# A change to a kernel

A Trainium2 kernel in raw Bass. Each change is traced through the code before it is run; then its result is given, and at the end why.

## The inputs

From the reference program:

~~~python
D_MODEL = 1024
BATCH = 1
SEQ = 256
DEPTH = 1
GRID_W = 64
CTX_LEN = 256
NORM_EPS = 1e-6
ROPE_BASE = 10000.0
MASK_VALUE = -1e30
DA_HEADS = 4
DA_HEAD_DIM = 64
Q_BLOCK = 128
WA_HEADS = 8
WA_KV_HEADS = 2
WA_GROUP = WA_HEADS // WA_KV_HEADS
WA_HEAD_DIM = 64
WINDOW = 128
BAND_BLOCK = WINDOW
QA_COLS = DA_HEADS * 2 * DA_HEAD_DIM
KA_COLS = DA_HEADS * 2 * DA_HEAD_DIM
VA_COLS = DA_HEADS * 2 * DA_HEAD_DIM
QB_COLS = WA_HEADS * WA_HEAD_DIM
KB_COLS = WA_KV_HEADS * WA_HEAD_DIM
VB_COLS = WA_KV_HEADS * WA_HEAD_DIM
IN_COLS = QA_COLS + KA_COLS + VA_COLS + QB_COLS + KB_COLS + VB_COLS
SPLIT_POINTS = [QA_COLS, QA_COLS + KA_COLS, QA_COLS + KA_COLS + VA_COLS,
                QA_COLS + KA_COLS + VA_COLS + QB_COLS,
                QA_COLS + KA_COLS + VA_COLS + QB_COLS + KB_COLS]
DA_OUT = DA_HEADS * 2 * DA_HEAD_DIM
WA_OUT = WA_HEADS * WA_HEAD_DIM
MIX_WIDTH = DA_OUT + WA_OUT
N_EXPERTS = 32
TOP_K = 4
D_EXPERT = 1024
SWIGLU_LIMIT = 7.0
MOBA_HEADS = 8
def setup_inputs(seed=0):
    out = dict(first_inputs(seed))
    for name, value in second_inputs(seed + 1).items():
        if name != "x":
            out[name + "_2"] = value
    return out
def setup_inputs(seed=0):
    import zlib
    import numpy as np
    out = dict(_drawn_inputs(seed))
    spreads = {}
    factors = {'norm1_g': 2.961,
     'lam_k1': 8.0,
     'lam_q2': 8.0,
     'sink': 64.0,
     'b_router': 3.815,
     'b_gate_up': 8.0,
     'b_down': 22.104,
     'norm_mem_2': 3.091,
     'ffn_conv_b_2': 3.446,
     'subln_g': 3.0,
     'swa_sinks_2': 4.478}
    for name, (base, spread) in spreads.items():
        noise = np.random.default_rng([zlib.crc32(name.encode()), seed]).standard_normal(out[name].shape)
        drawn = base * np.exp(spread * noise) if base else spread * noise
        out[name] = __import__('jax').numpy.asarray(drawn.astype(out[name].dtype))
    for name, factor in factors.items():
        out[name] = (out[name] * factor).astype(out[name].dtype)
    return out
~~~

## The kernel

This version passes the check below. Parts that the changes do not touch are left out, as marked.

~~~python
from contextlib import ExitStack
import numpy as np
import concourse.bass as bass
from concourse import mybir
F32 = mybir.dt.float32
I32 = mybir.dt.int32
U32 = mybir.dt.uint32
ALU = mybir.AluOpType
ACT = mybir.ActivationFunctionType
AX = mybir.AxisListType
P = 128
D = 1024
KC = D // P
T = 256
TT = T // P
GRID_W = 64
EPS = 1e-6
HD = 64
QK_SCALE = HD ** -0.5
MEM_SCALE = P ** -0.5
MASKED = -1e30
LAM_INIT = 0.2
N_EXPERTS = 32
TOP_K = 4
SLOTS = 64
ROUNDS_MORE = T // SLOTS - 1
D_EXPERT = 1024
FFN = 2816
FC = FFN // P
SWIGLU_LIMIT = 7.0
SWIGLU_ALPHA = 1.702
NUM_BUCKETS = 32
RING = 6
SLOT = 4096
UNITS_EXPERT = 6
SMALL = [("ident", 128), ("tri", 128), ("cos", T), ("sin", T), ("wmask", 2 * P), ("iota_slot", 128),
# ... lines 37 to 40 left out
SMALL_AT = {}
SMALL_N = 0
# ... lines 43 to 45 left out
AT_X = 0
AT_HX = 2048
AT_YT = 6144
AT_QA, AT_KA, AT_QB, AT_KB, AT_VA, AT_VB = 8192, 9216, 11264, 12288, 13312, 15360
AT_CS, AT_ROW = 15872, 16128
AT_SQ, AT_R, AT_SH, AT_T1 = 16384, 17408, 17920, 18432
AT_E, AT_MEM, AT_PT = 18944, 20992, 23040
AT_BUCKET, AT_BROW = 18944, 23552
AT_HX2, AT_HX2TM = 2048, 4096
AT_XG, AT_SGT, AT_S, AT_SG, AT_SEL = 6144, 7168, 7424, 7680, 7936
AT_KME, AT_VME, AT_BIAS, AT_BGU, AT_BDN = 8192, 9216, 10240, 13312, 15360
AT_G, AT_LIN, AT_SIGM, AT_U, AT_A, AT_AT, AT_Y = 16384, 16896, 17408, 17920, 18432, 18944, 19456
AT_PICK, AT_GT, AT_LAM = 19968, 20224, 23040
AT_SQ2 = 24320
AT_H, AT_QMB, AT_KMB = 2048, 6144, 7168
AT_VMB, AT_VSW, AT_KSW, AT_QSW, AT_QME = 13312, 14336, 14592, 15104, 16128
AT_S2, AT_E2, AT_P2, AT_PT2, AT_OMB = 17152, 18176, 19200, 20224, 21248
AT_OSW, AT_OME = 6144, 7168
AT_GMB, AT_GSW, AT_GME = 4096, 22272, 10240
AT_MERGED, AT_MIX, AT_SQ3 = 13312, 15360, 17408
AT_FT, AT_UB, AT_GELU, AT_SQ4 = 4096, 9728, 11776, 12288
ARENA = 25088
def build(nc, io, out):
    ctx = ExitStack()
    with ctx:
        def sb(name, shape, dt=F32):
            return ctx.enter_context(nc.sbuf_tensor(name, shape, dt))
        def sem(name):
            return ctx.enter_context(nc.semaphore(name))
        ring = sb("ring", [P, RING, SLOT])
        small = sb("small", [P, SMALL_N])
        arena = sb("arena", [P, ARENA])
# ... lines 78 to 105 left out
        ps = ctx.enter_context(nc.psum_tensor("ps", [P, 8, 512], F32))
        bias_rows = nc.dram_tensor("bias_rows", [16, 512], F32)
        def col(name):
            at, width = SMALL_AT[name]
            return small[:, at:at + width]
        def buf(at, *shape):
            n = 1
            for s in shape:
                n *= s
            v = arena[:, at:at + n]
            if len(shape) == 2:
                return v.rearrange("p (a b) -> p a b", a=shape[0])
            if len(shape) == 3:
                return v.rearrange("p (a b c) -> p a b c", a=shape[0], b=shape[1])
            return v
        def slot(u, a):
            return ring[:, u % RING, :].rearrange("p (a n) -> p a n", a=a)
# ... lines 123 to 149 left out
        h, k_me, v_me = buf(AT_H, KC, T), buf(AT_KME, 4, T), buf(AT_VME, TT, 512)
# ... lines 151 to 176 left out
        proj_mm, proj_dve, proj_act = sem("proj_mm"), sem("proj_dve"), sem("proj_act")
        sc_mm, max_set, exp_set, p_set = sem("sc_mm"), sem("max_set"), sem("exp_set"), sem("p_set")
# ... lines 179 to 191 left out
        kv_mm, kv_act = sem("kv_mm"), sem("kv_act")
# ... lines 193 to 200 left out
            def __init__(self, pre):
                self.gather_mm, self.x_ready = sem(pre + "gather_mm"), sem(pre + "x_ready")
                self.s_ready, self.sel_ready = sem(pre + "s_ready"), sem(pre + "sel_ready")
                self.sg_ready, self.h_free = sem(pre + "sg_ready"), sem(pre + "h_free")
                self.g_ready, self.sig_ready = sem(pre + "g_ready"), sem(pre + "sig_ready")
                self.u_ready, self.a_ready = sem(pre + "u_ready"), sem(pre + "a_ready")
                self.at_mm, self.at_ready = sem(pre + "at_mm"), sem(pre + "at_ready")
                self.sgt_mm, self.sgt_ready = sem(pre + "sgt_mm"), sem(pre + "sgt_ready")
                self.y_ready, self.round_done = sem(pre + "y_ready"), sem(pre + "round_done")
                self.shifted = sem(pre + "shifted")
        MAIN, MORE = MoeSems("m_"), MoeSems("f_")
        more_full = [sem(f"more_full{i}") for i in range(RING)]
        MAIN.units, MAIN.units0, MAIN.full, MAIN.full0 = moe_units, 0, slot_full, lambda u: filled(u)
        MORE.units, MORE.units0, MORE.full, MORE.full0 = more_units, 1, more_full, lambda u: 16
        def blocks(w, c0, width):
            return w.rearrange("(k p) n -> p k n", p=P)[:, :, c0:c0 + width]
        def rows(w, k0, nk):
            return w.rearrange("(k p) n -> p k n", p=P)[:, k0:k0 + nk, :]
        w_mod, w_in, w_out = io["w_mod"][0], io["w_in"][0], io["w_out"][0]
        w_in2, w_kv, w_out2 = io["w_in_2"][0], io["w_mem_kv_2"][0], io["w_out_2"][0]
        w_up, w_down2 = io["w_ffn_up_2"][0], io["w_ffn_down_2"][0]
        w_gu, w_dn = io["w_gate_up"][0], io["w_down"][0]
        first = [blocks(w_mod, 512 * u, 512) for u in range(4)]
        U_IN = len(first)
        first += [blocks(w_in, 512 * u, 512) for u in range(4)] + [blocks(w_in, 2048, 256)]
        U_MOD2 = len(first)
        first += [blocks(w_mod, 512 * u, 512) for u in range(4, 12)]
        U_OUT = len(first)
        first += [blocks(w_out, 512 * u, 512) for u in range(2)]
        U_KV = len(first)
        first += [blocks(w_kv, 512 * u, 512) for u in range(2)]
        U_MOE = len(first)
        U_C = U_MOE + UNITS_EXPERT * N_EXPERTS
        V_IN = U_C
        second = [blocks(w_in2, 512 * u, 512) for u in range(4)] + [blocks(w_in2, 2048, 256)]
        second += [blocks(w_in2, 2304 + 512 * u, 512) for u in range(7)]
        V_BR = U_C + len(second)
        second += [rows(io[n][0], 0, 4) for n in ("w_branch_moba_2", "w_branch_swa_2", "w_branch_mem_2")]
        V_OUT = U_C + len(second)
        second += [blocks(w_out2, 512 * u, 512) for u in range(2)]
        V_UP = U_C + len(second)
        second += [blocks(w_up, 512 * u, 512) for u in range(FC // 2)]
        V_DN = U_C + len(second)
        second += [rows(w_down2, 4 * u, min(4, FC - 4 * u)) for u in range((FC + 3) // 4)]
        def unit_dst(u, src):
            n = 1
            for s in src.shape[1:]:
                n *= s
            return ring[:, u % RING, 0:n].rearrange("p (k n) -> p k n", k=src.shape[1])
        def filled(u):
            return 16 * (u // RING + 1)
        JOBS = ([("qa", 0), ("qa", 1)] + [("ka", i) for i in range(4)] + [("va", i) for i in range(4)]
                + [("qb", 0), ("qb", 1), ("kb", 0), ("kb", 1), ("vb", 0)])
        ROPED = [i for i, (n, _) in enumerate(JOBS) if n[0] in "qk"]
        COPIED = [i for i, (n, _) in enumerate(JOBS) if n[0] in "kv"]
        EARLY = 10
        def upto(jobs, n):
            return sum(j <= n for j in jobs)
        N_DA, N_AT = 8, 16
        def step_a(a):
            return (a // 4, a % 4) if a < N_DA else ((a - N_DA) % 2, (a - N_DA) // 2)
        def p_upto(a):
            return a + 1 if a < N_DA else N_DA + 2 * (a - N_DA + 1)
        TURNS = []
# ... lines 265 to 268 left out
                    TURNS.append(("p", a - 1, 1))
            if a in (7, 11):
                TURNS.append(("y", a // 8, 0))
        def turn(kind, a, c=0):
            return TURNS.index((kind, a, c))
        ADA_STEP = 5
        def ada_at(a):
            return 4 + a - ADA_STEP if ADA_STEP <= a < ADA_STEP + 8 else None
        C_JOBS = ([("qmb", 0), ("qmb", 1), ("kmb", 0), ("kmb", 1),
                   ("vmb", 0), ("vmb", 1), ("qsw", 0), ("qsw", 1), ("ksw", 0), ("vsw", 0), ("qme", 0), ("qme", 1)]
                  + [("gate", i) for i in range(12)])
        C_EARLY, N_C = 6, 24
        def c_filler(a):
            return C_EARLY + a if a < 14 else (C_EARLY + a - 2 if 16 <= a < 20 else None)
        def step_c(a):
            kind, j, qt = a // 8, a % 8 // 2, a % 2
            return kind, j, qt, (T if kind == 2 else P * (qt + 1)), (1 if kind == 2 else 2)
        NORM1, NORM_MEM, NORM2, NORM_FINAL, NORM_PRE, NORM_POST, NORM_FFN, NORM_LAST = range(8)
        def chain(engine, done):
            count = [0]
            def link(ins):
                count[0] += 1
                ins.then_inc(done, 1)
                engine.wait_ge(done, count[0])
            return link
        block = ctx.enter_context(nc.Block())
        freed = [(ada_mm, n + 1) for n in range(4)]
        freed += [(proj_mm, 2), (proj_mm, 6), (proj_mm, 10), (proj_mm, 12), (proj_mm, 15)]
        freed += [(ada_mm, n + 1) for n in range(4, 12)] + [(out_mm, 2), (out_mm, 4)]
        freed += [(kv_mm, 2), (kv_mm, 4)]
        freed += [(moe_units, n + 1) for n in range(UNITS_EXPERT * N_EXPERTS)]
        freed += [(c_mm, 2 * n + 2) for n in range(12)]
        freed += [(br_mm, 4 * n + 4) for n in range(3)] + [(mix_mm, 2), (mix_mm, 4)]
        freed += [(up_mm, 2 * n + 2) for n in range(FC // 2)] + [(dn_mm, n + 1) for n in range((FC + 3) // 4)]
        @block.sync
        def _(sp):
            def load(u, dst, src):
                if u >= RING:
                    sp.wait_ge(*freed[u - RING])
                sp.dma_start(dst, src).then_inc(slot_full[u % RING], 16)
            gu_rows = w_gu.rearrange("e (k p) n -> e p k n", p=P)
            dn_rows = w_dn.rearrange("e (k p) n -> e p k n", p=P)
            def expert_unit(e, q):
                if q < 4:
                    return slot(U_MOE + q, 2), gu_rows[e, :, 2 * q:2 * q + 2, :]
                return slot(U_MOE + q, 4), dn_rows[e, :, 4 * (q - 4):4 * (q - 4) + 4, :]
# ... lines 315 to 341 left out
        def bias_loads(engine, group, landed):
            for qt in range(TT):
                keys, at = P * (qt + 1), P * qt
                for quad in range(4):
                    q_last = P * qt + 32 * quad + 31
                    src = bass.AP(bias_rows, 512 * 8 * group + T - 1 - q_last, [[1, 32], [512, 8], [1, keys]])
                    engine.dma_start(bias[32 * quad:32 * quad + 32, :, at:at + keys], src).then_inc(landed, 16)
        BIAS_LOADS = 4 * TT
        @block.gpsimd
        def _(pool):
            nc.gpsimd.memset(ones[:], 1.0).then_inc(ones_set, 1)
            nc.gpsimd.memset(cs, 0.0).then_inc(cs_zero, 1)
            pool.wait_ge(pv_mm, N_AT)
            nc.gpsimd.memset(b_gu, 0.0).then_inc(bgu_zero, 1)
            pool.wait_ge(c_max, 8)
            bias_loads(pool, 1, sw_bias_in)
        @block.tensor
        def _(pe):
            def mm(out_, lhsT, rhs, start, stop, **kw):
                return nc.tensor.matmul(out_, lhsT, rhs, start=start, stop=stop, **kw)
# ... lines 362 to 365 left out
            def sum_squares(norm, src, bank, width):
                for k in range(KC):
                    pe.wait_ge(sq_set, KC * norm + k + 1)
                    mm(ps[:, bank, 0:width], ones[:], src[:, k % 2, :], k == 0, k == KC - 1).then_inc(sq_used, 1)
# ... lines 370 to 372 left out
            def ada_rows(n, bank):
                u = n if n < 4 else U_MOD2 + n - 4
                w = slot(u, KC)
                pe.wait_ge(slot_full[u % RING], filled(u))
                if n:
                    pe.wait_ge(ada_row, n)
                for k in range(KC):
                    for j in range(4):
                        last = mm(ps[32 * j:32 * j + 32, bank, 0:P], cs[:, k, :], w[:, k, P * j:P * j + P],
                                  k == 0, k == KC - 1)
                last.then_inc(ada_mm, 1)
            def ada_turn(n, bank):
                pe.wait_ge(ada_row, n + 1)
                if n:
                    pe.wait_ge(ada_col, n)
                nc.tensor.transpose(ps[:, bank, 0:P], modrow[:, n % 2, :], ident).then_inc(ada_t, 1)
# ... lines 389 to 395 left out
            def project(n):
                name, i = JOBS[n]
                if n >= 2:
                    pe.wait_ge(proj_dve, upto(ROPED, n - 2))
                    if upto(COPIED, n - 2):
                        pe.wait_ge(proj_act, upto(COPIED, n - 2))
                bank = n % 2
                u = U_IN + {"qa": 0, "ka": 1, "va": 2, "qb": 3, "kb": 4, "vb": 4}[name]
                pe.wait_ge(slot_full[u % RING], filled(u))
                w = ring[:, u % RING, 0:2048].rearrange("p (k n) -> p k n", k=KC) if u == U_IN + 4 else slot(u, KC)
                def normed(k):
                    if n == 0:
                        pe.wait_ge(hx_x, k + 1)
                    if n == 2:
                        pe.wait_ge(hx_c, k + 1)
                if name in ("qa", "qb"):
                    for c in range(2):
                        m = 2 * i + c
                        for k in range(KC):
                            if c == 0:
                                normed(k)
                            last = mm(ps[:, bank, T * c:T * c + T], w[:, k, P * m:P * m + P], hx[:, k, 0:T],
                                      k == 0, k == KC - 1)
                elif name == "ka":
                    for k in range(KC):
                        normed(k)
                        last = mm(ps[:, bank, :], w[:, k, P * i:P * i + P], hx[:, k, :], k == 0, k == KC - 1)
                elif name == "kb":
                    for k in range(KC):
                        for half in range(2):
                            last = mm(ps[HD * half:HD * half + HD, bank, :], w[:, k, HD * i:HD * i + HD], hx[:, k, :],
                                      k == 0, k == KC - 1)
                elif name == "va":
                    for k in range(KC):
                        last = mm(ps[:, bank, :], hx[:, k, P * i:P * i + P], w[:, k, :], k == 0, k == KC - 1)
                else:
                    for t in range(4):
                        for k in range(KC):
                            last = mm(ps[:, bank, P * t:P * t + P], hx[:, k, P * t:P * t + P], w[:, k, P:2 * P],
                                      k == 0, k == KC - 1)
                last.then_inc(proj_mm, 1)
            for n in range(EARLY):
                project(n)
            def scores(a):
                qt, j = step_a(a)
                b = a % 2
                if a == 0:
                    pe.wait_ge(proj_dve, upto(ROPED, EARLY - 1))
                    pe.wait_ge(proj_act, upto(COPIED, EARLY - 1))
                    pe.wait_ge(ada_col, 4)
                    pe.wait_ge(ms_set, NORM_MEM + 1)
                if a == N_DA:
                    pe.wait_ge(proj_dve, len(ROPED))
                    pe.wait_ge(proj_act, len(COPIED))
                if a >= 2:
                    pe.wait_ge(exp_set, 2 * (a - 1))
                for c in range(2):
                    half = slice(HD * c, HD * c + HD)
                    q = (qa if a < N_DA else qb)[half, j, P * qt:P * qt + P]
                    k = ka[half, j, :] if a < N_DA else kb[half, j // 2, :]
                    last = mm(ps[:, 4 + 2 * b + c, :], q, k, True, True)
                last.then_inc(sc_mm, 1)
            def turn_bank(kind, a, c=0):
                n = turn(kind, a, c)
                if n:
                    pe.wait_ge(pt_set, n)
                src = y_da if kind == "y" else e_a[:, a % 2, c]
                if kind == "y":
                    pe.wait_ge(yda_set, a + 1)
                else:
                    pe.wait_ge(p_set, p_upto(a) if a < N_DA else p_upto(a - 1) + c + 1)
                for kt in range(4):
                    last = nc.tensor.transpose(ps[:, 2, P * kt:P * kt + P], src[:, P * kt:P * kt + P], ident)
                last.then_inc(pt_mm, 1)
            def values(a):
                qt, j = step_a(a)
                pe.wait_ge(pt_set, turn("p", a, int(a >= N_DA)) + 1)
                if a < N_DA:
                    if a == 4:
                        pe.wait_ge(ov_set, 1)
                    for kt in range(4):
                        last = mm(ps[:, 3, P * j:P * j + P], pT_a[a % 2][:, 0, kt, :], va[:, kt, P * j:P * j + P],
                                  kt == 0, kt == 3)
                else:
                    if a == N_DA:
                        pe.wait_ge(ov_set, 2)
                    else:
                        pe.wait_ge(pv_set, a - N_DA)
                    kv = j // 2
                    for kt in range(4):
                        for c in range(2):
                            last = mm(ps[HD * c:HD * c + HD, 3, 0:P], vb[:, kt, HD * kv:HD * kv + HD],
                                      pT_a[a % 2][:, c, kt, :], kt == 0, kt == 3)
                last.then_inc(pv_mm, 1)
            for a in range(N_AT + 2):
                if a < N_AT:
                    scores(a)
                if EARLY + a < len(JOBS):
                    project(EARLY + a)
                if ada_at(a) is not None:
                    if a == ADA_STEP:
                        pe.wait_ge(proj_dve, len(ROPED))
                        pe.wait_ge(proj_act, len(COPIED))
                    else:
                        ada_turn(ada_at(a) - 1, 0)
                    ada_rows(ada_at(a), 1)
                if a == ADA_STEP + 8:
                    ada_turn(11, 0)
                if 1 <= a <= N_AT:
                    turn_bank("p", a - 1)
                if a >= 2:
                    values(a - 2)
                if N_DA < a <= N_AT:
                    turn_bank("p", a - 1, 1)
                if a in (7, 11):
                    turn_bank("y", a // 8)
            def memory_job(n):
                u, i, bank = U_KV + n // 2, n % 2, 6 + n % 2
                w = slot(u, KC)
                if n == 0:
                    pe.wait_ge(exp_set, 2 * N_AT)
                    pe.wait_ge(mem_set, KC)
                if n >= 2:
                    pe.wait_ge(kv_act, n - 1)
                pe.wait_ge(slot_full[u % RING], filled(u))
                if n < 2:
                    for c in range(2):
                        m = 2 * i + c
                        for k in range(KC):
                            last = mm(ps[:, bank, T * c:T * c + T], w[:, k, P * m:P * m + P], memT[:, k, :],
                                      k == 0, k == KC - 1)
                else:
                    for k in range(KC):
                        last = mm(ps[:, bank, :], memT[:, k, P * i:P * i + P], w[:, k, :], k == 0, k == KC - 1)
                last.then_inc(kv_mm, 1)
            pe.wait_ge(ada_col, 12)
            pe.wait_ge(pt_set, len(TURNS))
            pe.wait_ge(pv_set, N_AT - N_DA)
            for n in range(4):
                u = U_OUT + n // 2
                w = slot(u, KC)
                pe.wait_ge(slot_full[u % RING], filled(u))
# ... lines 538 to 540 left out
                    m = 2 * (n % 2) + c
                    for k in range(KC):
                        last = mm(ps[:, n % 2, T * c:T * c + T], w[:, k, P * m:P * m + P], yT[:, k, :],
                                  k == 0, k == KC - 1)
                last.then_inc(out_mm, 1)
            sum_squares(NORM2, sq2, 2, T)
            memory_job(0)
            for t in range(TT):
                for k in range(KC):
                    if t == 0:
                        pe.wait_ge(hx2_set, k + 1)
                    last = mm(ps[:, 3, 32 * t:32 * t + 32], hx2[:, k, P * t:P * t + P],
                              col("w_router")[:, 32 * k:32 * k + 32], k == 0, k == KC - 1)
# ... lines 554 to 557 left out
                if n >= 2:
                    pe.wait_ge(tm_set, n - 1)
                for c in range(4):
                    last = nc.tensor.transpose(ps[:, n % 2, P * c:P * c + P], hx2[:, 4 * half + c, P * t:P * t + P],
                                               ident)
                last.then_inc(tm_mm, 1)
            memory_job(1)
            pe.wait_ge(route_set, 1)
            for t in range(TT):
                mm(ps[:, 4, 32 * t:32 * t + 32], col("tri"), chosen[:, t, :], True, t == 0)
                if t:
                    mm(ps[:, 4, 32 * t:32 * t + 32], ones[:], chosen[:, 0, :], False, True)
            for t in range(TT):
                last = mm(ps[:, 4, 64:96], ones[:], chosen[:, t, :], t == 0, t == TT - 1)
            last.then_inc(rank_mm, 1)
            for t in range(TT):
                last = nc.tensor.transpose(ps[0:32, 5, P * t:P * t + P], gates[:, t, 0:N_EXPERTS], ident)
            last.then_inc(gt_mm, 1)
            memory_job(2)
            memory_job(3)
            pe.wait_ge(gt_set, 1)
            pe.wait_ge(bdn_in, 16)
            pe.wait_ge(most_set, 1)
            pe.wait_ge(kv_act, 4)
            for m in range(KC):
                mm(ps[:, 4 + m // 2, T * (m % 2):T * (m % 2) + T], b_dn[0:N_EXPERTS, P * m:P * m + P], gates_t[:],
                   m % 2 == 0, False, skip_group_check=True)
            pe.wait_ge(ms_set, NORM2 + 1)
            pe.wait_ge(tm_set, 4)
            pe.wait_ge(log_set, 1)
            pe.wait_ge(bgu_in, 16)
            def round_pe(S, r):
                def gather(half):
                    for c in range(4):
                        for t in range(TT):
                            last = mm(ps[:, 2, P * c:P * c + P], hx2tm[:, t, P * (4 * half + c):P * (4 * half + c) + P],
                                      s_hot[:, t].rearrange("p a b -> p (a b)"), t == 0, t == TT - 1)
                    last.then_inc(S.gather_mm, 1)
                def combine():
                    for c in range(4):
                        for half in range(2):
                            m = 4 * half + c
                            rows_ = slice(SLOTS * half, SLOTS * half + SLOTS)
                            last = mm(ps[:, 4 + m // 2, T * (m % 2):T * (m % 2) + T], y_e[rows_, P * c:P * c + P],
                                      sgt[rows_, :], False, False, skip_group_check=True)
                    return last
# ... lines 604 to 665 left out
            def if_more(engine):
                engine.wait_ge(most_set, 1)
                return engine.If(engine.value_load(most_i[0:1, 0:1], min_val=0, max_val=T) > SLOTS)
# ... lines 669 to 673 left out
            C_UNIT = {"qmb": (V_IN, 0), "kmb": (V_IN + 1, 0), "vmb": (V_IN + 2, 0),
# ... lines 675 to 725 left out
            def turn_c(a):
                kind, j, qt, keys, heads = step_c(a)
                if a >= 1:
                    pe.wait_ge(c_pts, a)
                pe.wait_ge(c_p, a + 1)
                nk = keys // P
                for c in range(heads):
                    for kt in range(nk):
                        at = P * (nk * c + kt)
                        last = nc.tensor.transpose(ps[:, 2, at:at + P], p_c[:, a % 2, c, P * kt:P * kt + P], ident)
                last.then_inc(c_pt, 1)
# ... lines 737 to 825 left out
        def _(act):
            A = nc.scalar.activation
# ... lines 828 to 837 left out
            A(lamv[:, 2:4], lamv[:, 0:2], ACT.Exp).then_inc(lame_set, 1)
            def square(norm, k, dst, src):
                if k >= 2:
                    act.wait_ge(sq_used, KC * norm + k - 1)
                A(dst, src, ACT.Square).then_inc(sq_set, 1)
            def root(norm):
                act.wait_ge(ms_set, norm + 1)
                A(nrm[:, 1], nrm[:, 0], ACT.Sqrt).then_inc(root_set, 1)
# ... lines 846 to 853 left out
            A(rope1, shuf, ACT.Sqrt).then_inc(root_set, 1)
            def ada_copy(n, bank):
                act.wait_ge(ada_mm, n + 1)
                if n >= 2:
                    act.wait_ge(ada_t, n - 1)
                A(modrow[:, n % 2], ps[:, bank, 0:P], ACT.Copy).then_inc(ada_row, 1)
            for n in range(4):
                ada_copy(n, 5)
# ... lines 862 to 870 left out
            def copy_job(n):
                name, i = JOBS[n]
                if n not in COPIED:
                    return
                act.wait_ge(proj_mm, n + 1)
                if name in ("ka", "kb"):
                    dst = ka if name == "ka" else kb
                    act.wait_ge(proj_dve, upto(ROPED, n))
                    A(dst[:, i, T:2 * T], ps[:, n % 2, T:2 * T], ACT.Copy).then_inc(proj_act, 1)
                elif name == "va":
                    A(va[:, i], ps[:, n % 2, :], ACT.Copy).then_inc(proj_act, 1)
                else:
                    A(vb, ps[:, n % 2, :].rearrange("p (a b) -> p a b", a=4), ACT.Copy).then_inc(proj_act, 1)
            for n in range(EARLY):
                copy_job(n)
            act.wait_ge(subln_set, 1)
            act.wait_ge(bias_out, 16)
            def copy_turn(kind, s, c=0):
                act.wait_ge(pt_mm, turn(kind, s, c) + 1)
                src = ps[:, 2, :].rearrange("p (a b) -> p a b", a=4)
                if kind == "y":
                    A(yT[:, 0:4, P * s:P * s + P], src, ACT.Copy, scale=subln_s[:, 0:1]).then_inc(pt_set, 1)
                else:
                    if s >= 2:
                        act.wait_ge(pv_mm, s - 1)
                    A(pT_a[s % 2][:, c], src, ACT.Copy).then_inc(pt_set, 1)
            for a in range(N_AT + 2):
                if a < N_AT:
                    b, j = a % 2, step_a(a)[1]
                    act.wait_ge(max_set, a + 1)
                    if a >= 2:
                        act.wait_ge(pt_mm, turn("p", a - 2, int(a - 2 >= N_DA)) + 1)
                    for c in range(2):
                        A(e_a[:, b, c], ps[:, 4 + 2 * b + c, :], ACT.Exp, bias=negm[:, b, c:c + 1], scale=QK_SCALE,
                          accum_out=esum[:, b, c:c + 1]).then_inc(exp_set, 1)
                    if a >= N_DA:
                        for c in range(2):
                            A(esink[:, b, c:c + 1], col("sink")[:, 2 * j + c:2 * j + c + 1], ACT.Exp,
                              bias=negm[:, b, c:c + 1]).then_inc(sinkexp_set, 1)
                if a in (6, 10):
                    act.wait_ge(oms_set, a // 6 if a == 6 else 2)
                    A(oss[:], oss[:], ACT.Sqrt).then_inc(oroot_set, 1)
                if EARLY + a < len(JOBS):
                    copy_job(EARLY + a)
                if ada_at(a) is not None:
                    ada_copy(ada_at(a), 1)
                if 1 <= a <= N_AT:
                    copy_turn("p", a - 1)
                if a - 2 in (3, 7):
                    act.wait_ge(pv_mm, a - 1)
                    if a - 2 == 7:
                        act.wait_ge(pt_mm, turn("y", 0) + 1)
                    A(y_da, ps[:, 3, :], ACT.Copy).then_inc(ov_set, 1)
                    act.wait_ge(ov_set, (a - 2) // 4 + 1)
                    A(o_sq, y_da, ACT.Square).then_inc(osq_set, 1)
                if a - 2 >= N_DA:
                    qt, j = step_a(a - 2)
                    act.wait_ge(pv_mm, a - 1)
                    A(yT[:, 4 + j, P * qt:P * qt + P], ps[:, 3, 0:P], ACT.Copy).then_inc(pv_set, 1)
                if N_DA < a <= N_AT:
                    copy_turn("p", a - 1, 1)
                if a in (7, 11):
                    copy_turn("y", a // 8)
            act.wait_ge(pv_mm, N_AT)
            act.dma_start(b_dn[0:N_EXPERTS], io["b_down"][0]).then_inc(bdn_in, 16)
            act.wait_ge(bias_out, 16)
            bias_loads(act, 0, bias_in)
            for k in range(KC):
                act.wait_ge(x1_set, k + 1)
                square(NORM2, k, sq2[:, k % 2], xT[:, k])
            root(NORM2)
            def copy_memory(n):
                act.wait_ge(kv_mm, n + 1)
                dst = k_me[:, 2 * n:2 * n + 2] if n < 2 else v_me[:, n - 2]
                src = ps[:, 6 + n % 2, :]
                A(dst, src.rearrange("p (a b) -> p a b", a=2) if n < 2 else src, ACT.Copy).then_inc(kv_act, 1)
            for k in range(KC):
                act.wait_ge(hx2_pre, k + 1)
                A(hx2[:, k], hx2[:, k], ACT.Identity, bias=modcol[:, 24 + k, 0:1]).then_inc(hx2_set, 1)
            act.wait_ge(bgu_zero, 1)
            act.dma_start(b_gu[0:N_EXPERTS], io["b_gate_up"][0]).then_inc(bgu_in, 16)
            for n in range(4):
                act.wait_ge(tm_mm, n + 1)
                A(hx2tm[:, n // 2, 512 * (n % 2):512 * (n % 2) + 512], ps[:, n % 2, :], ACT.Copy).then_inc(tm_set, 1)
            act.wait_ge(top_set, 1)
            for t in range(TT):
                A(top_e[:, t], top_v[:, t, 0:TOP_K], ACT.Exp, bias=top_n[:, t:t + 1],
                  accum_out=top_s[:, t:t + 1]).then_inc(tope_set, 1)
            copy_memory(0)
            act.wait_ge(gt_mm, 1)
            A(gates_t[:], ps[0:N_EXPERTS, 5, 0:T], ACT.Copy).then_inc(gt_set, 1)
            copy_memory(1)
            copy_memory(2)
            copy_memory(3)
            def round_act(S, r):
                A(y_e, small[:, SMALL_AT["cos"][0]:SMALL_AT["cos"][0] + 512], ACT.Copy, scale=0.0).then_inc(S.y_ready, 1)
                A(sgt, cos, ACT.Copy, scale=0.0).then_inc(S.sgt_ready, 1)
                def copy_gather(half, n):
                    act.wait_ge(S.gather_mm, n)
                    A(xg[:, 4 * half:4 * half + 4, :], ps[:, 2, :].rearrange("p (a b) -> p a b", a=4),
                      ACT.Copy).then_inc(S.x_ready, 1)
                for half in range(2):
                    copy_gather(half, r * 34 + (half + 1))
                with act.Fori(0, N_EXPERTS // 2) as i:
                    for j in range(2):
                        e = i * 2 + j
                        act.wait_ge(S.g_ready, r * 32 + (e + 1))
                        A(sig_e, g_e, ACT.Sigmoid, scale=SWIGLU_ALPHA).then_inc(S.sig_ready, 1)
                        act.wait_ge(S.sgt_mm, r * 32 + (e + 1))
                        A(sgt, ps[:, 3, 0:T], ACT.Copy).then_inc(S.sgt_ready, 1)
                        if j == 1:
                            for half in range(2):
                                copy_gather(half, r * 34 + (i * 2 + (half + 3)))
                        act.wait_ge(S.at_mm, r * 32 + (e + 1))
                        A(aT_e, ps[:, 2, :].rearrange("p (a b) -> p a b", a=4), ACT.Copy).then_inc(S.at_ready, 1)
                        act.wait_ge(S.units, (r * N_EXPERTS + e) * UNITS_EXPERT + (UNITS_EXPERT + S.units0))
                        A(y_e, ps[:, 3, :], ACT.Copy).then_inc(S.y_ready, 1)
                act.wait_ge(S.round_done, r + 1)
            round_act(MAIN, 0)
# ... lines 990 to 993 left out
            def copy_c(n):
# ... lines 995 to 1005 left out
                else:
                    to = {"qmb": q_mb, "kmb": k_mb, "qsw": q_sw, "ksw": k_sw, "qme": q_me}[name]
                    dst, src = to[:, 2 * i:2 * i + 2], pair
                A(dst, src, ACT.Copy).then_inc(c_act, 1)
            for k in range(KC):
                act.wait_ge(x2_pre, k + 1)
# ... lines 1012 to 1082 left out
        def _(dve):
            V = nc.vector
# ... lines 1085 to 1108 left out
            def inverse_rms(norm, bank):
                dve.wait_ge(sq_used, KC * (norm + 1))
                V.tensor_scalar(nrm[:, 0], ps[:, bank, 0:T], 1.0 / D, EPS, ALU.mult, ALU.add).then_inc(ms_set, 1)
                dve.wait_ge(root_set, norm + 1)
                link(V.reciprocal(rinv, nrm[:, 1]))
            def times(dst, src, g):
                return V.scalar_tensor_tensor(dst, src, g, rinv, ALU.mult, ALU.mult)
            def ada_columns(n, bank):
                dve.wait_ge(ada_t, n + 1)
                src = ps[:, bank, 0:P].rearrange("p (j v) -> p j v", j=4)[:, :, 0:2]
                b_mod = col("b_mod")[:, 4 * n:4 * n + 4].unsqueeze(2).to_broadcast([P, 4, 2])
                V.tensor_tensor(modcol[:, 4 * n:4 * n + 4, :], src, b_mod, ALU.add).then_inc(ada_col, 1)
# ... lines 1121 to 1135 left out
            def rope(n):
                if n not in ROPED:
                    return
                name, i = JOBS[n]
                dve.wait_ge(proj_mm, n + 1)
                if name in ("qa", "qb"):
                    w, dst = 2 * T, (qa if name == "qa" else qb)[:, 2 * i:2 * i + 2]
                else:
                    w, dst = T, (ka if name == "ka" else kb)[:, i:i + 1, 0:T]
                nt = w // T
                def wide(x):
                    return x.rearrange("p (a b) -> p a b", a=nt)
                if n:
                    dve.wait_ge(proj_dve, upto(ROPED, n - 1))
                V.tensor_tensor(wide(rope1[:, 0:w]), wide(ps[:, n % 2, 0:w]),
                                cos.unsqueeze(1).to_broadcast([P, nt, T]), ALU.mult)
                link(V.stream_shuffle(shuf[:, 0:w], ps[:, n % 2, 0:w], swap16))
                link(V.tensor_tensor(wide(shuf[:, 0:w]), wide(shuf[:, 0:w]),
                                     sin.unsqueeze(1).to_broadcast([P, nt, T]), ALU.mult))
                V.tensor_tensor(dst, wide(rope1[:, 0:w]), wide(shuf[:, 0:w]), ALU.add).then_inc(proj_dve, 1)
            for n in range(EARLY):
                rope(n)
            def maxima(a):
# ... lines 1159 to 1167 left out
                if a < N_DA:
                    V.tensor_scalar(negm[:, b], mx[:, b], -QK_SCALE, None, ALU.mult).then_inc(max_set, 1)
                else:
                    link(V.scalar_tensor_tensor(mx[:, b], mx[:, b], QK_SCALE, col("sink")[:, 2 * j:2 * j + 2], ALU.mult,
                                                ALU.max))
                    V.tensor_scalar(negm[:, b], mx[:, b], -1.0, None, ALU.mult).then_inc(max_set, 1)
            def normalise(s):
                b = s % 2
                dve.wait_ge(exp_set, 2 * (s + 1))
                if s < N_DA:
                    link(V.reciprocal(rsum[:, b], esum[:, b]))
                    link(V.tensor_tensor(fneg[:], rsum[:, b, 1:2], neg_lam, ALU.mult))
                    link(V.tensor_scalar(e_a[:, b, 1], e_a[:, b, 1], fneg[:, 0:1], None, ALU.mult))
                    V.scalar_tensor_tensor(e_a[:, b, 0], e_a[:, b, 0], rsum[:, b, 0:1], e_a[:, b, 1], ALU.mult,
                                           ALU.add).then_inc(p_set, 1)
                else:
                    dve.wait_ge(sinkexp_set, 2 * (s - N_DA + 1))
                    link(V.tensor_tensor(tot[:], esum[:, b], esink[:, b], ALU.add))
                    link(V.reciprocal(rsum[:, b], tot[:]))
                    for c in range(2):
                        V.tensor_scalar(e_a[:, b, c], e_a[:, b, c], rsum[:, b, c:c + 1], None,
                                        ALU.mult).then_inc(p_set, 1)
            for a in range(N_AT + 1):
                if a < N_AT:
                    maxima(a)
                if a >= 1:
                    normalise(a - 1)
                if EARLY + a < len(JOBS):
                    rope(EARLY + a)
                if ada_at(a) is not None and a > ADA_STEP:
                    ada_columns(ada_at(a) - 1, 0)
                if a == ADA_STEP + 8:
                    ada_columns(11, 0)
                heads = lambda x: x.rearrange("p (a b) -> p a b", a=4)
                if a in (5, 9):
                    dve.wait_ge(osq_set, a // 4)
                    link(V.tensor_reduce(oss[:], heads(o_sq), AX.X, ALU.add))
                    V.tensor_scalar(oss[:], oss[:], 1.0 / P, EPS, ALU.mult, ALU.add).then_inc(oms_set, 1)
                if a in (6, 10):
# ... lines 1207 to 1225 left out
            link(last)
            V.tensor_scalar(top_n[:], top_v[:, :, 0], -1.0, None, ALU.mult).then_inc(top_set, 1)
            for t in range(TT):
                last = V.max_index(top_i[:, t], top_v[:, t], logits[:, t])
# ... lines 1230 to 1258 left out
                def one_hots(e0):
                    for t in range(TT):
                        for jj in range(2):
                            last = V.tensor_scalar(s_hot[:, t, jj], col("iota_slot")[:, 0:SLOTS],
                                                   rank[:, t, bass.ds(e0 + jj, 1)], None, ALU.is_equal)
                    last.then_inc(S.s_ready, 1)
                def selector(e):
                    V.tensor_copy(esel, ident[:, bass.ds(e, 1)].to_broadcast([P, SLOTS])).then_inc(S.sel_ready, 1)
                def gated(e, also=None):
                    for t in range(TT):
                        last = V.tensor_scalar(sg_hot[:, t], col("iota_slot"), rank[:, t, bass.ds(e, 1)],
                                               gates[:, t, bass.ds(e, 1)], ALU.is_equal, ALU.mult)
                        if t == 0 and also is not None:
                            last.then_inc(also, 1)
                    last.then_inc(S.sg_ready, 1)
# ... lines 1274 to 1305 left out
            def before_experts():
                dve.wait_ge(bias_in, 16 * BIAS_LOADS)
                flat = arena[:, AT_BIAS:AT_BIAS + 8 * 384]
                link(V.stream_shuffle(flat, flat, reverse32))
# ... lines 1310 to 1385 left out
            def product(n):
                dve.wait_ge(gelu_set, n + 1)
                dve.wait_ge(conv_set, 2 * n + 2)
                V.tensor_tensor(fT[:, 2 * n:2 * n + 2], gelu, u_val[n % 2], ALU.mult).then_inc(f_set, 1)
# ... lines 1390 to 1415 left out
def chunks_first(v):
    return np.asarray(v).reshape(-1, P).T
def features_first(x):
    return np.ascontiguousarray(np.asarray(x)[0].T.reshape(KC, P, T).transpose(1, 0, 2))
def everywhere(v):
    return np.broadcast_to(np.asarray(v).reshape(1, -1), (P, np.asarray(v).size))
# ... lines 1422 to 1446 left out
_BIG = ["w_mod", "w_in", "w_out", "w_gate_up", "w_down", "b_gate_up", "b_down", "w_in_2", "w_mem_kv_2",
        "w_branch_moba_2", "w_branch_swa_2", "w_branch_mem_2", "w_out_2", "w_ffn_up_2", "w_ffn_down_2"]
def kernel(**inputs):
# ... lines 1450 to 1454 left out
    for name, src in (("b_mod", "b_mod"), ("norm1_g", "norm1_g"), ("norm2_g", "norm2_g"), ("final_g", "final_g"),
                      ("mix_pre", "norm_mix_pre_2"), ("mix_post", "norm_mix_post_2"), ("ffn_pre", "norm_ffn_pre_2"),
                      ("ffn_post", "norm_ffn_post_2"), ("mem_g", "norm_mem_2"), ("subln", "subln_g"),
                      ("conv_w", "ffn_conv_w_2"), ("conv_b", "ffn_conv_b_2")):
# ... lines 1459 to 1462 left out
    for name, src in (("sink", "sink"), ("swa_sink", "swa_sinks_2"), ("b_router", "b_router")):
# ... lines 1464 to 1476 left out
    for n, a in arrays.items():
        a = np.ascontiguousarray(a)
        feeds["in_" + n] = a
        io[n] = nc.dram_tensor("in_" + n, a.shape, mybir.dt.from_np(a.dtype), kind="ExternalInput").ap()
    out = nc.dram_tensor("out_0", (P, KC, T), F32, kind="ExternalOutput").ap()
# ... lines 1482 to 1485 left out
~~~

## The check

Each version is built for the chip and then run in the instruction-level simulator with its race detector on. The run must end, and the outputs must be finite and agree with the reference within bounds. A version can fail by a data race, a semaphore race, a deadlock, NaN or inf, wrong values, a read of memory that it has not written, or a refusal by the build. The simulator fills memory that was never written with NaN and refuses most reads of bytes that still belong to an earlier tile.

## Change 1, to the kernel above

~~~diff
--- before.py
+++ after.py
@@ -51,9 +51,9 @@
 AT_SQ, AT_R, AT_SH, AT_T1 = 16384, 17408, 17920, 18432
 AT_E, AT_MEM, AT_PT = 18944, 20992, 23040
 AT_BUCKET, AT_BROW = 18944, 23552
-AT_HX2, AT_HX2TM = 2048, 4096
+AT_HX2, AT_HX2TM = 2048, 8192
 AT_XG, AT_SGT, AT_S, AT_SG, AT_SEL = 6144, 7168, 7424, 7680, 7936
-AT_KME, AT_VME, AT_BIAS, AT_BGU, AT_BDN = 8192, 9216, 10240, 13312, 15360
+AT_KME, AT_VME, AT_BIAS, AT_BGU, AT_BDN = 4096, 5120, 10240, 13312, 15360
 AT_G, AT_LIN, AT_SIGM, AT_U, AT_A, AT_AT, AT_Y = 16384, 16896, 17408, 17920, 18432, 18944, 19456
 AT_PICK, AT_GT, AT_LAM = 19968, 20224, 23040
 AT_SQ2 = 24320
@@ -61,7 +61,7 @@
 AT_VMB, AT_VSW, AT_KSW, AT_QSW, AT_QME = 13312, 14336, 14592, 15104, 16128
 AT_S2, AT_E2, AT_P2, AT_PT2, AT_OMB = 17152, 18176, 19200, 20224, 21248
 AT_OSW, AT_OME = 6144, 7168
-AT_GMB, AT_GSW, AT_GME = 4096, 22272, 10240
+AT_GMB, AT_GSW, AT_GME = 8192, 22272, 10240
 AT_MERGED, AT_MIX, AT_SQ3 = 13312, 15360, 17408
 AT_FT, AT_UB, AT_GELU, AT_SQ4 = 4096, 9728, 11776, 12288
 ARENA = 25088
@@ -223,12 +223,12 @@
         first = [blocks(w_mod, 512 * u, 512) for u in range(4)]
         U_IN = len(first)
         first += [blocks(w_in, 512 * u, 512) for u in range(4)] + [blocks(w_in, 2048, 256)]
+        U_KV = len(first)
+        first += [blocks(w_kv, 512 * u, 512) for u in range(2)]
         U_MOD2 = len(first)
         first += [blocks(w_mod, 512 * u, 512) for u in range(4, 12)]
         U_OUT = len(first)
         first += [blocks(w_out, 512 * u, 512) for u in range(2)]
-        U_KV = len(first)
-        first += [blocks(w_kv, 512 * u, 512) for u in range(2)]
         U_MOE = len(first)
         U_C = U_MOE + UNITS_EXPERT * N_EXPERTS
         V_IN = U_C
@@ -272,8 +272,12 @@
         def turn(kind, a, c=0):
             return TURNS.index((kind, a, c))
         ADA_STEP = 5
+        KV_STEP = len(JOBS) - EARLY
+        ADA_STEP = KV_STEP + 4
+        def kv_at(a):
+            return a - KV_STEP if KV_STEP <= a < ADA_STEP else None
         def ada_at(a):
-            return 4 + a - ADA_STEP if ADA_STEP <= a < ADA_STEP + 8 else None
+            return 4 + 2 * (a - ADA_STEP) if ADA_STEP <= a < ADA_STEP + 4 else None
         C_JOBS = ([("qmb", 0), ("qmb", 1), ("kmb", 0), ("kmb", 1),
                    ("vmb", 0), ("vmb", 1), ("qsw", 0), ("qsw", 1), ("ksw", 0), ("vsw", 0), ("qme", 0), ("qme", 1)]
                   + [("gate", i) for i in range(12)])
@@ -294,8 +298,8 @@
         block = ctx.enter_context(nc.Block())
         freed = [(ada_mm, n + 1) for n in range(4)]
         freed += [(proj_mm, 2), (proj_mm, 6), (proj_mm, 10), (proj_mm, 12), (proj_mm, 15)]
+        freed += [(kv_mm, 2), (kv_mm, 4)]
         freed += [(ada_mm, n + 1) for n in range(4, 12)] + [(out_mm, 2), (out_mm, 4)]
-        freed += [(kv_mm, 2), (kv_mm, 4)]
         freed += [(moe_units, n + 1) for n in range(UNITS_EXPERT * N_EXPERTS)]
         freed += [(c_mm, 2 * n + 2) for n in range(12)]
         freed += [(br_mm, 4 * n + 4) for n in range(3)] + [(mix_mm, 2), (mix_mm, 4)]
@@ -487,34 +491,13 @@
                             last = mm(ps[HD * c:HD * c + HD, 3, 0:P], vb[:, kt, HD * kv:HD * kv + HD],
                                       pT_a[a % 2][:, c, kt, :], kt == 0, kt == 3)
                 last.then_inc(pv_mm, 1)
-            for a in range(N_AT + 2):
-                if a < N_AT:
-                    scores(a)
-                if EARLY + a < len(JOBS):
-                    project(EARLY + a)
-                if ada_at(a) is not None:
-                    if a == ADA_STEP:
-                        pe.wait_ge(proj_dve, len(ROPED))
-                        pe.wait_ge(proj_act, len(COPIED))
-                    else:
-                        ada_turn(ada_at(a) - 1, 0)
-                    ada_rows(ada_at(a), 1)
-                if a == ADA_STEP + 8:
-                    ada_turn(11, 0)
-                if 1 <= a <= N_AT:
-                    turn_bank("p", a - 1)
-                if a >= 2:
-                    values(a - 2)
-                if N_DA < a <= N_AT:
-                    turn_bank("p", a - 1, 1)
-                if a in (7, 11):
-                    turn_bank("y", a // 8)
             def memory_job(n):
-                u, i, bank = U_KV + n // 2, n % 2, 6 + n % 2
+                u, i, bank = U_KV + n // 2, n % 2, n % 2
                 w = slot(u, KC)
                 if n == 0:
-                    pe.wait_ge(exp_set, 2 * N_AT)
                     pe.wait_ge(mem_set, KC)
+                    pe.wait_ge(proj_dve, len(ROPED))
+                    pe.wait_ge(proj_act, len(COPIED))
                 if n >= 2:
                     pe.wait_ge(kv_act, n - 1)
                 pe.wait_ge(slot_full[u % RING], filled(u))
@@ -528,6 +511,31 @@
                     for k in range(KC):
                         last = mm(ps[:, bank, :], memT[:, k, P * i:P * i + P], w[:, k, :], k == 0, k == KC - 1)
                 last.then_inc(kv_mm, 1)
+            for a in range(N_AT + 2):
+                if a < N_AT:
+                    scores(a)
+                if EARLY + a < len(JOBS):
+                    project(EARLY + a)
+                if kv_at(a) is not None:
+                    memory_job(kv_at(a))
+                unit = ada_at(a)
+                if unit is not None:
+                    if a == ADA_STEP:
+                        pe.wait_ge(kv_act, 4)
+                    ada_rows(unit, 1)
+                if 1 <= a <= N_AT:
+                    turn_bank("p", a - 1)
+                if unit is not None:
+                    ada_turn(unit, 0)
+                    ada_rows(unit + 1, 1)
+                if a >= 2:
+                    values(a - 2)
+                if N_DA < a <= N_AT:
+                    turn_bank("p", a - 1, 1)
+                if unit is not None:
+                    ada_turn(unit + 1, 0)
+                if a in (7, 11):
+                    turn_bank("y", a // 8)
             pe.wait_ge(ada_col, 12)
             pe.wait_ge(pt_set, len(TURNS))
             pe.wait_ge(pv_set, N_AT - N_DA)
@@ -544,7 +552,6 @@
                                   k == 0, k == KC - 1)
                 last.then_inc(out_mm, 1)
             sum_squares(NORM2, sq2, 2, T)
-            memory_job(0)
             for t in range(TT):
                 for k in range(KC):
                     if t == 0:
@@ -561,7 +568,6 @@
                     last = nc.tensor.transpose(ps[:, n % 2, P * c:P * c + P], hx2[:, 4 * half + c, P * t:P * t + P],
                                                ident)
                 last.then_inc(tm_mm, 1)
-            memory_job(1)
             pe.wait_ge(route_set, 1)
             for t in range(TT):
                 mm(ps[:, 4, 32 * t:32 * t + 32], col("tri"), chosen[:, t, :], True, t == 0)
@@ -573,12 +579,9 @@
             for t in range(TT):
                 last = nc.tensor.transpose(ps[0:32, 5, P * t:P * t + P], gates[:, t, 0:N_EXPERTS], ident)
             last.then_inc(gt_mm, 1)
-            memory_job(2)
-            memory_job(3)
             pe.wait_ge(gt_set, 1)
             pe.wait_ge(bdn_in, 16)
             pe.wait_ge(most_set, 1)
-            pe.wait_ge(kv_act, 4)
             for m in range(KC):
                 mm(ps[:, 4 + m // 2, T * (m % 2):T * (m % 2) + T], b_dn[0:N_EXPERTS, P * m:P * m + P], gates_t[:],
                    m % 2 == 0, False, skip_group_check=True)
@@ -894,6 +897,11 @@
                     if s >= 2:
                         act.wait_ge(pv_mm, s - 1)
                     A(pT_a[s % 2][:, c], src, ACT.Copy).then_inc(pt_set, 1)
+            def copy_memory(n):
+                act.wait_ge(kv_mm, n + 1)
+                dst = k_me[:, 2 * n:2 * n + 2] if n < 2 else v_me[:, n - 2]
+                src = ps[:, n % 2, :]
+                A(dst, src.rearrange("p (a b) -> p a b", a=2) if n < 2 else src, ACT.Copy).then_inc(kv_act, 1)
             for a in range(N_AT + 2):
                 if a < N_AT:
                     b, j = a % 2, step_a(a)[1]
@@ -912,10 +920,14 @@
                     A(oss[:], oss[:], ACT.Sqrt).then_inc(oroot_set, 1)
                 if EARLY + a < len(JOBS):
                     copy_job(EARLY + a)
+                if kv_at(a) is not None:
+                    copy_memory(kv_at(a))
                 if ada_at(a) is not None:
                     ada_copy(ada_at(a), 1)
                 if 1 <= a <= N_AT:
                     copy_turn("p", a - 1)
+                if ada_at(a) is not None:
+                    ada_copy(ada_at(a) + 1, 1)
                 if a - 2 in (3, 7):
                     act.wait_ge(pv_mm, a - 1)
                     if a - 2 == 7:
@@ -939,11 +951,6 @@
                 act.wait_ge(x1_set, k + 1)
                 square(NORM2, k, sq2[:, k % 2], xT[:, k])
             root(NORM2)
-            def copy_memory(n):
-                act.wait_ge(kv_mm, n + 1)
-                dst = k_me[:, 2 * n:2 * n + 2] if n < 2 else v_me[:, n - 2]
-                src = ps[:, 6 + n % 2, :]
-                A(dst, src.rearrange("p (a b) -> p a b", a=2) if n < 2 else src, ACT.Copy).then_inc(kv_act, 1)
             for k in range(KC):
                 act.wait_ge(hx2_pre, k + 1)
                 A(hx2[:, k], hx2[:, k], ACT.Identity, bias=modcol[:, 24 + k, 0:1]).then_inc(hx2_set, 1)
@@ -956,12 +963,8 @@
             for t in range(TT):
                 A(top_e[:, t], top_v[:, t, 0:TOP_K], ACT.Exp, bias=top_n[:, t:t + 1],
                   accum_out=top_s[:, t:t + 1]).then_inc(tope_set, 1)
-            copy_memory(0)
             act.wait_ge(gt_mm, 1)
             A(gates_t[:], ps[0:N_EXPERTS, 5, 0:T], ACT.Copy).then_inc(gt_set, 1)
-            copy_memory(1)
-            copy_memory(2)
-            copy_memory(3)
             def round_act(S, r):
                 A(y_e, small[:, SMALL_AT["cos"][0]:SMALL_AT["cos"][0] + 512], ACT.Copy, scale=0.0).then_inc(S.y_ready, 1)
                 A(sgt, cos, ACT.Copy, scale=0.0).then_inc(S.sgt_ready, 1)
@@ -1194,10 +1197,9 @@
                     normalise(a - 1)
                 if EARLY + a < len(JOBS):
                     rope(EARLY + a)
-                if ada_at(a) is not None and a > ADA_STEP:
-                    ada_columns(ada_at(a) - 1, 0)
-                if a == ADA_STEP + 8:
-                    ada_columns(11, 0)
+                if ada_at(a) is not None:
+                    ada_columns(ada_at(a), 0)
+                    ada_columns(ada_at(a) + 1, 0)
                 heads = lambda x: x.rearrange("p (a b) -> p a b", a=4)
                 if a in (5, 9):
                     dve.wait_ge(osq_set, a // 4)
~~~

### Trace

1. The hunks, in the diff's order:
   - Address constants: `AT_HX2TM` 4096 to 8192, `AT_KME` 8192 to 4096, `AT_VME` 9216 to 5120, `AT_GMB` 4096 to 8192.
   - `first`: the two `w_kv` units move before the eight late `w_mod` units.
   - Step helpers: new `KV_STEP`, `ADA_STEP`, `kv_at`; `ada_at` steps by two.
   - `freed`: the `kv_mm` entries move with the units.
   - TensorE: `memory_job` goes into the attention loop on banks 0/1; ada units go two per step; the waits on `exp_set` 2*N_AT and the later `kv_act` 4 go away.
   - ScalarE: `copy_memory` moves into the loop and reads banks 0/1; two `ada_copy` calls per step.
   - VectorE: two `ada_columns` calls per step.

2. Address extents, in fp32 columns. `hx` is KC*512 = 4096, so 2048..6144. `k_me` is 4*256 = 1024 at 4096..5120, and `v_me` is 2*512 at 5120..6144. `hx2tm` is 2048 at 8192..10240, ending where `AT_BIAS` starts. `g_mb` holds a third of 12 gate jobs of two 256-wide chunks, 2048 columns, at 8192..10240, below `AT_GME` 10240. The arena does not grow.

3. Does `copy_memory(0)` overwrite a live `hx`? JOBS has 2+4+4+2+2+1 = 15 entries, so the last `project(14)` runs at a=4. `KV_STEP` = 5. `memory_job(0)` first does `pe.wait_ge(proj_dve, len(ROPED))` and `pe.wait_ge(proj_act, len(COPIED))`, reached only after all projection results were consumed. ScalarE then waits `kv_mm` 1. Every `hx` read has completed. Closed.

4. Does anything overwrite `k_me`/`v_me` before the second layer uses them? `hx2` is 2048..4096, `AT_YT` and `AT_XG` start at 6144, `AT_H` is 2048..4096, `AT_QMB` starts at 6144. The former tenants at 4096, `hx2tm` and `g_mb`, moved away. `AT_FT` = 4096 belongs to the FFN, after memory attention. The views `y_da` and `o_sq` are defined on left-out lines; no printed constant places them there.

5. Does `hx2tm` at 8192 meet live `qa` (8192..9216) or `ka` (9216..11264)? Its copies wait `tm_mm`, produced after all attention on TensorE. `k_me` no longer sits there. `g_mb` reuses it after the MoE gathers, in the order it used before. `kmb` at 7168..8192 ends exactly at the boundary. The FFN's `AT_UB` 9728..11776 now also covers the last 512 columns of `g_mb`, which the branch merge consumes before the FFN. No collision is shown.

6. Ring units: 0..3 mod, 4..8 in, 9..10 kv, 11..18 mod, 19..20 out, `U_MOE` 21 as before. `freed` indices: 0..3 `ada_mm`, 4..8 `proj_mm`, 9 `(kv_mm, 2)`, 10 `(kv_mm, 4)`, 11..18 `ada_mm` 5..12, 19..20 `out_mm`. The lists agree. Unit 9 loads after `ada_mm` 4, unit 10 after `proj_mm` 2, unit 14 after `proj_mm` 15, unit 15 after `kv_mm` 2. Before `kv_mm` reaches 2, TensorE waited `slot_full[3]` for unit 9, so each slot semaphore has one load in flight. The expert units keep their slots.

7. Is `memT` ready in step 5? The wait `pe.wait_ge(mem_set, KC)` remains. Its producer is on left-out lines. The printed `scores(0)` already waits `ms_set` NORM_MEM+1, and `inverse_rms` emits that statistic and `rinv` together, so the norm is formed before the attention loop proceeds. `memT` at 20992..23040 touches neither `AT_E` nor `AT_PT`. If `mem_set` were raised only after the loop this would hang, but nothing printed says so.

8. Banks for the memory jobs: jobs 0..3 use banks 0,1,0,1. Job 2 waits `kv_act` 1 and job 3 waits `kv_act` 2, so each bank is read out first. Scores use 4..7, transposes 2, values 3. The Trainium skill's PSUM page makes simultaneous access by two engines to one bank and quadrant an error; these waits exclude it. At a=9 `pe.wait_ge(kv_act, 4)` precedes `ada_rows(4, 1)`, so banks 0 and 1 are both free for ada work. That wait also orders later TensorE reads of `k_me` and `v_me`.

9. Ada steps: `ada_at` gives 4,6,8,10 at a = 9..12. `ada_rows(5)` waits `ada_row` 5, so bank 1 was copied. `ada_turn(5)` waits `ada_col` 5, so bank 0 was read. `ada_copy(5)` waits `ada_t` 4; `modrow[1]` was last transposed by unit 3. At the last step `ada_turn(11)` waits `ada_row` 12 and `ada_col` 11. The tail waits `ada_col` 12 before the output projection reuses the banks.

10. Could the new order deadlock at a=9? TensorE: `scores(9)`, rows 4, turn p8 c0, turn 4, rows 5, values 7, turn p8 c1, turn 5. ScalarE: exp 9, copy 4, p8 c0, copy 5, `y_da`, p8 c1. VectorE: maxima 9, normalise 8, columns 4, columns 5. Turn p8 needs `p_set` from normalise 8, issued before the columns. Copy 5 needs rows 5, which needs only copy 4. The `y_da` copy needs values 7, ahead of turn 5. Columns 5 needs turn 5, which needs columns 4 and copy 5. No cycle.

11. At a=10, ScalarE needs `oms_set` 2, raised by VectorE at a=9 after `osq_set` 2. Values 8 needs `ov_set` 2 from a=9. VectorE finishes columns 7 before the partly unseen `if a in (6, 10)` work; the second y turn comes only at a=11. At a=12, values 10 needs `pv_set` 2 from ScalarE's a=11, and turn 11 follows. The chain advances. For a = 5..8 only TensorE and ScalarE gain work, in matching order: `copy_memory` before `copy_turn`, `memory_job` before `turn_bank`.

12. The removed `exp_set` 32 wait guarded banks 6/7. `turn_bank("p", 15)` waits `p_set` counts that VectorE raises after `exp_set` 32, so ScalarE's reads are ordered before TensorE's later writes to banks 4..7. Bank 5 remains guarded by `gt_set` and bank 4 by `most_set`. The removed later `kv_act` wait has nothing left in banks 6/7 to guard.

13. `b_dn` at 15360..16384 covers `cs` and `modrow`. Its DMA waits `pv_mm` 16, issued in a=17, after every ada matmul and transpose. The matmul order the Trainium skill's TensorE page states, completion in program order, carries those reads.

14. No printed line yields a fault. The riskiest new access is `copy_memory` writing 4096..6144 inside the loop, closed by the full `proj_dve` and `proj_act` waits in `memory_job(0)`. The remaining doubt is the unseen `mem_set` producer and the hidden buffer views. The forecast is a pass.

Verdict before the run: it passes the check (chance of passing: 83 in 100).

### Result

The version passed the check.

## Why change 1 passed

A near version failed with a data race:

~~~text
RaceCondition: Single-core race (core 0)
WRITE(arena) without proper synchronization with prior op READ(arena) which is PE instruction #433, but this WRITE is only synchronized with PE instructions through #424.
Prior Instruction I-883 :  PE Matmult wait:S[exp_set]>=12 out=[dt.float32@ps_set+3072:[[4096, 128], [1, 512]]] in=[dt.float32@arena_set+10752:[[25088, 64], [1, 512]], dt.float32@arena_set+9088:[[25088, 64], [1, 128]]] start_tensor_calc=True stop_tensor_calc=True tile_size=(64, 128) tile_position=(0, 0) 
[cut]
~~~

From that version to this one:

~~~diff
--- before.py
+++ after.py
@@ -52,7 +52,7 @@
 AT_E, AT_MEM, AT_PT = 18944, 20992, 23040
 AT_BUCKET, AT_BROW = 18944, 23552
-AT_HX2, AT_HX2TM = 2048, 4096
+AT_HX2, AT_HX2TM = 2048, 8192
 AT_XG, AT_SGT, AT_S, AT_SG, AT_SEL = 6144, 7168, 7424, 7680, 7936
-AT_KME, AT_VME, AT_BIAS, AT_BGU, AT_BDN = 8192, 9216, 10240, 13312, 15360
+AT_KME, AT_VME, AT_BIAS, AT_BGU, AT_BDN = 4096, 5120, 10240, 13312, 15360
 AT_G, AT_LIN, AT_SIGM, AT_U, AT_A, AT_AT, AT_Y = 16384, 16896, 17408, 17920, 18432, 18944, 19456
 AT_PICK, AT_GT, AT_LAM = 19968, 20224, 23040
@@ -62,5 +62,5 @@
 AT_S2, AT_E2, AT_P2, AT_PT2, AT_OMB = 17152, 18176, 19200, 20224, 21248
 AT_OSW, AT_OME = 6144, 7168
-AT_GMB, AT_GSW, AT_GME = 4096, 22272, 10240
+AT_GMB, AT_GSW, AT_GME = 8192, 22272, 10240
 AT_MERGED, AT_MIX, AT_SQ3 = 13312, 15360, 17408
 AT_FT, AT_UB, AT_GELU, AT_SQ4 = 4096, 9728, 11776, 12288
~~~

The change moves `copy_memory` into the attention loop, so the arena space for `k_me` and `v_me` must be dead by the time it is written there, at steps 5 to 8. In the passing version they fill 4096..6144, the upper half of `hx` (2048..6144). `project(14)` is the last reader of `hx`, at a=4. `memory_job(0)` then waits `pe.wait_ge(proj_dve, len(ROPED))` and `pe.wait_ge(proj_act, len(COPIED))`. `act.wait_ge(kv_mm, n + 1)` carries that order to ScalarE's writes.

The near version kept `k_me` at 8192..9216, exactly `qa`, and `v_me` on the first half of `ka`. The message's read is `scores(7)`, c=0: `exp_set` >= 12 is 2*(7-1), 9088 is `qa` j=3, qt=1, 10752 is `ka` j=3, and ps+3072 is bank 6.

The writer is cut. It is likely `copy_memory(1)`, which writes 8704..9216 at a=6 after waiting `kv_mm` 2. Four transposes and four value matmuls separate `memory_job(1)` from `scores(7)`, which fits #424 and #433. `kv_mm` orders only earlier TensorE work, and that write would also destroy queries still needed.

The rule, taken from the message, is that a write must be ordered after every prior read of its bytes. Moving `AT_KME` and `AT_VME` satisfies it. `hx2tm` and `g_mb` move to 8192 because their old place at 4096 now holds memory keys and values.

The trace in hindsight. The forecast was right. Step 3, with step 2's extents, decided it: the new home is dead `hx`, closed by the full `proj_dve` and `proj_act` waits. Step 5 noted that `k_me` had left `qa`.

Step 7 is false in "emits that statistic and `rinv` together": `ms_set` rises first, and `rinv` follows only after the `root_set` wait. Step 10 is false in "which needs only copy 4": `ada_rows(5, 1)` also waits `slot_full[0]` >= `filled(12)` = 48 and stands behind the p8 turn and turn 4. Neither alters the outcome.

Steps 4 and 7 left open the hidden `y_da`/`o_sq` views and the `mem_set` producer. The pass settles both for the simulator; a run on the chip is not run.

To carry over. When a copy is hoisted into an earlier loop, check that its destination is dead at the new time. A semaphore from its own producer orders earlier reads on that engine, but not the later `scores` that still read `qa` and `ka`.
